# A change to a kernel

A Trainium2 kernel in raw Bass. Each change is traced through the code before it is run; then its result is given, and at the end why.

## The inputs

From the reference program:

~~~python
D_MODEL = 1024
BATCH = 1
SEQ = 1024
DEPTH = 2
DEC_BATCH = 8
DEC_SEQ = 4
PAST_LEN = 8192
PAGE_SIZE = 128
MIX_WIDTH = D_MODEL
MLA_DIM = MIX_WIDTH // 2
RWKV_DIM = MIX_WIDTH // 4
CONV_DIM = MIX_WIDTH - MLA_DIM - RWKV_DIM
MLA_HEADS = 8
MLA_V_DIM = MLA_DIM // MLA_HEADS
MLA_NOPE_DIM = 64
MLA_ROPE_DIM = 32
MLA_Q_RANK = 192
MLA_KV_RANK = 128
ROPE_THETA = 10000.0
ATTN_SCALE = (MLA_NOPE_DIM + MLA_ROPE_DIM) ** -0.5
Q_BLOCK = 128
RWKV_HEAD_DIM = 64
RWKV_HEADS = RWKV_DIM // RWKV_HEAD_DIM
DECAY_LORA = 64
ICLR_LORA = 64
GATE_LORA = 128
GN_EPS = 64e-5
CONV_WIDTH = 3
MLA_PROJ = MLA_Q_RANK + MLA_KV_RANK + MLA_ROPE_DIM
RWKV_PROJ = 3 * RWKV_DIM + DECAY_LORA + ICLR_LORA + GATE_LORA
CONV_PROJ = 3 * CONV_DIM
IN_COLS = MLA_PROJ + RWKV_PROJ + CONV_PROJ
N_GROUPS = 4
EXPERTS_PER_GROUP = 8
N_EXPERTS = N_GROUPS * EXPERTS_PER_GROUP
TOP_K = 2
EXPERT_FF = 256
MOE_BLOCK = 128
ALPHA = (2 * DEPTH) ** 0.25
BETA = (8 * DEPTH) ** -0.25
LN_EPS = 1e-5
RMS_EPS = 1e-6
~~~

The reference program's inputs, by name, type and shape:

~~~text
x_prompt: float32 [1, 1024, 1024]
x_sample: float32 [8, 4, 1024]
cache_ckv: float32 [2, 640, 128, 128]
cache_krope: float32 [2, 640, 128, 32]
state_wkv: float32 [2, 8, 4, 64, 64]
state_shift: float32 [2, 8, 1024]
state_conv: float32 [2, 8, 2, 256]
page_table: int32 [8, 64]
ln_in_g: float32 [1024]
ln_in_b: float32 [1024]
w_in: float32 [2, 1024, 2144]
g_qn: float32 [2, 192]
w_uq: float32 [2, 192, 8, 96]
g_kvn: float32 [2, 128]
w_uk: float32 [2, 128, 8, 64]
w_uv: float32 [2, 128, 8, 64]
mu_shift: float32 [2, 1024]
w0: float32 [2, 256]
w_decay: float32 [2, 64, 256]
a0: float32 [2, 256]
w_iclr: float32 [2, 64, 256]
w_gate_out: float32 [2, 128, 256]
k_k: float32 [2, 256]
k_a: float32 [2, 256]
r_k: float32 [2, 4, 64]
lnx_g: float32 [2, 256]
lnx_b: float32 [2, 256]
conv_w: float32 [2, 3, 256]
w_out: float32 [2, 1024, 1024]
ln1_g: float32 [2, 1024]
ln1_b: float32 [2, 1024]
w_group_router: float32 [2, 1024, 4]
b_group_router: float32 [2, 4]
w_expert_router: float32 [2, 1024, 32]
b_expert_router: float32 [2, 32]
w_exp_gate: float32 [2, 32, 1024, 256]
w_exp_up: float32 [2, 32, 1024, 256]
w_exp_down: float32 [2, 32, 256, 1024]
ln2_g: float32 [2, 1024]
ln2_b: float32 [2, 1024]
~~~

## The kernel

This version passes the check below. Parts that the changes do not touch are left out, as marked.

~~~python
from contextlib import ExitStack
import math
import numpy as np
import concourse.bass as bass
from concourse import mybir
F32 = mybir.dt.float32
I32 = mybir.dt.int32
ACT = mybir.ActivationFunctionType
ALU = mybir.AluOpType
AX = mybir.AxisListType
ds = bass.ds
L, D, P = 2, 1024, 128
SEQ, NB, NT = 1024, 8, 4
NPT = SEQ // P
TILES = NPT + 1
# ... lines 16 to 20 left out
MLA = QR + KR + RR
# ... lines 22 to 27 left out
NE, FF, BLK = 32, 256, 64
# ... lines 29 to 32 left out
SKIP = L * NE * P
# ... lines 34 to 53 left out
C_REV = C_ROWM + NB
C_VALID = C_REV + NE
C_PMOD = C_VALID + TILES
C_MH = C_PMOD + 1
C_OWN, C_TO_A = C_MH + 1, C_MH + 1 + NE
# ... lines 59 to 61 left out
C_QUAD = C_SEG4 + WS
C_END = C_QUAD + 1
NCB = -(-TOK // BLK)
Q_COL, Q_BLK, Q_FIRST = 0, P, P + NCB - 1
Q_TOK = Q_FIRST + NE
Q_END = Q_TOK + 2 * TILES
# ... lines 68 to 78 left out
R_END = 868
# ... lines 80 to 131 left out
        self.sem, self.count, self.made = sem, {}, 0
    def plan(self, stage, steps):
        for s in steps:
            assert (stage, s) not in self.count, (stage, s)
            self.count[stage, s] = len(self.count) + 1
    def at(self, stage, step):
        return self.count[stage, step]
    def mark(self, stage, step):
        self.made += 1
        assert self.count[stage, step] == self.made, (stage, step, self.count[stage, step], self.made)
        return 1
# ... lines 143 to 171 left out
def plan(T):
    heads, three = range(NH), range(3)
    T["dve"].plan("init", ["zero", "idx"])
    for l in range(L + 1):
# ... lines 176 to 198 left out
        for i, j in zip(order, order[1:]):
# ... lines 200 to 203 left out
            if i == NPT:
# ... lines 205 to 207 left out
                for n, side in (("pe_a", PE_S0), ("act_a", ACT_S0), ("dve_a", DVE_S0), ("pool_a", POOL_S0)):
                    for step in side:
                        T[n].plan(("a", l, i if step[0] == "1" else j), [step[1:]])
                continue
            if i:
                for n, own in (("pe_a", PE_A), ("act_a", ACT_A), ("dve_a", DVE_A)):
                    for step in own:
                        T[n].plan(("a", l, i - 1 if step[0] == "1" else i), [step[1:]])
            for n, seam in (("pe_a", PE_SEAM), ("act_a", ACT_SEAM), ("dve_a", DVE_SEAM), ("pool_a", POOL_SEAM)):
                for step in seam:
                    t = i if step[0] == "1" else j
                    if t is not None:
                        T[n].plan(("a", l, t), [step[1:]])
# ... lines 221 to 227 left out
        for i in range(NPT + 1):
            if i:
                two = i > 4
                pts = [[f"pt{h}.0"] + ([f"pt{h}.1"] if two else []) for h in heads]
                if i == NPT:
                    T["pe_b"].plan(("att", l, i - 1), ["s0"])
                    T["pe_b"].plan(("satt", l, i - 1), PE_SATT[-1:])
                T["pe_b"].plan(("att", l, i - 1), ["s0", "s1"][i == NPT:] + sum([pts[h] + ([f"s{h + 2}"] if h + 2 < NH else []) + ([f"pv{h // 2}"] if h % 2 else [])
# ... lines 236 to 238 left out
                else:
                    begun = ["p0", "pt0.0", "p1"] + pts[0][1:] + sum([[f"p{h + 1}"] + pts[h] for h in (1, 2)], [])
                T["act_b"].plan(("att", l, i - 1), begun + sum([([f"p{h + 1}"] if h + 1 < NH else []) + pts[h] for h in range(3, NH)], []) + ["R"])
                T["dve_b"].plan(("att", l, i - 1), [f"s{h}" for h in heads] + ["rden", "a"])
            if i < NPT:
# ... lines 244 to 249 stand in the diff
                T["pe"].plan(("lg", l, n - 1), ["xT"])
# ... lines 251 to 263 stand in the diff
        T["pe"].plan(("moe", l), ["gu0"])
        T["act"].plan(("moe", l), ["gu0"])
        T["dve"].plan(("moe", l), ["xT0", "xT1", "hid0", "xT2"])
        for p in range(NE):
            T["pe"].plan(("moe", l), ([f"dn{p - 1}"] if p else []) + [f"hT{p}"] + ([f"gu{p + 1}"] if p + 1 < NE else []))
            T["act"].plan(("moe", l), ([f"dn{p - 1}"] if p else []) + [f"hT{p}"] + ([f"gu{p + 1}"] if p + 1 < NE else []))
            T["dve"].plan(("moe", l), ([f"yb{p - 1}"] if p else []) + ([f"hid{p + 1}"] if p + 1 < NE else []) + ([f"xT{p + 3}"] if p + 3 < NE else []))
# ... lines 271 to 273 left out
def build(nc, a, o, scratch):
    with ExitStack() as ctx:
        def sem(name):
            return ctx.enter_context(nc.semaphore(name))
        T = {n: Track(sem(n + "_done")) for n in "pe act dve pool pe_a act_a dve_a pool_a pe_b act_b dve_b pe_s act_s dve_s".split()}
        plan(T)
        pe_m, act_m, dve_m, pool_m, pe_a, act_a, dve_a, pool_a, pe_b, act_b, dve_b, pe_s, act_s, dve_s = T.values()
# ... lines 281 to 294 left out
        def sb(name, shape, dt=F32, scope=ctx):
            return scope.enter_context(nc.sbuf_tensor(name, shape, dt))
        cst = sb("cst", [P, C_END])
        ident, ones = cst[:, C_ID:C_ID + P], cst[:, C_ONES:C_ONES + P]
        vec, vech, omu = sb("vec", [P, V_END]), sb("vech", [P, 6]), sb("omu", [P, 8])
        rows = sb("rows", [P, R_END])
        carry, xss, cvss, shp, cvs = sb("carry", [P, 16]), sb("xss", [P, 8, WS]), sb("cvss", [P, 6, WS]), sb("shp", [P, 8, WS]), sb("cvs", [P, 96])
        gates, m8, den, rden, negm = sb("gates", [P, 2, TILES]), sb("m8", [P, 8]), sb("den", [P, 8]), sb("rden", [P, 8]), sb("negm", [P, 8])
# ... lines 303 to 306 left out
        dga = sb("dga", [P, 2 * TILES], I32)
        idall = sb("idall", [P, 4 * NE], I32)
        rowA, offA = sb("rowA", [P, NE], I32), sb("offA", [1, NE], I32)
        erow = sb("erow", [P, 1])
        bns, lnt = sb("bns", [P, 2, 12]), sb("lnt", [P, 2, 4])
        with ExitStack() as s:
            c_a, c_b, c_x, c_h = ([sb(f"c_{n}{u}", [P, D], scope=s) for u in three] for n in "abxh")
# ... lines 314 to 316 left out
            stage, mst = [sb(f"stage{u}", [P, 512], scope=s) for u in range(5)], [sb(f"mst{u}", [P, MLA], scope=s) for u in range(2)]
# ... lines 318 to 340 left out
        with ExitStack() as s:
            w_out = sb("w_out", [P, 8, D], scope=s)
            o_mixT, o_h = ([sb(f"o_{n}{u}", [P, D], scope=s) for u in three] for n in ("mixT", "h"))
            o_x, o_xT, lnr1 = sb("o_x", [P, D], scope=s), sb("o_xT", [P, D], scope=s), sb("lnr1", [P, 2 * D], scope=s)
            wr, lg = sb("wr", [P, 8, 36], scope=s), sb("lg", [P, TILES, 36], scope=s)
            r_t = [sb(f"r_t{k}", [P, 288], scope=s) for k in range(12)]
            r_pos, r_cnt, r_n64 = sb("r_pos", [P, 14 * TILES], scope=s), sb("r_cnt", [P, NE, NCB], scope=s), sb("r_n64", [P, 2 * TILES, NCB - 1], scope=s)
            r_k, r_col = sb("r_k", [P, 2 * TILES, NE], scope=s), sb("r_col", [P, 2 * TILES, P], scope=s)
            r_own, rcst = sb("r_own", [P, 2 * TILES, NE], scope=s), sb("rcst", [P, Q_END], scope=s)
            r_e, r_sum = sb("r_e", [P, 2, TILES * NE], scope=s), sb("r_sum", [P, TILES, NE], scope=s)
            r_who = sb("r_who", [P, NE, NE], scope=s)
            r_part, r_g = sb("r_part", [P, 4 * P], scope=s), sb("r_g", [P, 36 + 5 * TILES], scope=s)
        with ExitStack() as s:
            xb = [sb(f"xb{k}", [P, D], scope=s) for k in range(2)]
# ... lines 355 to 360 left out
        X = [grams[:, 512 * k:512 * k + 512].rearrange("p (h t) -> p h t", h=4) for k in range(10)]
# ... lines 362 to 383 left out
        ps = ctx.enter_context(nc.psum_tensor("ps", [P, 4096], F32))
        pA, pB, pC, pD = (ps[:, 1024 * k:1024 * k + 1024] for k in range(4))
        bank = [ps[:, 512 * k:512 * k + 512] for k in range(8)]
        K, Q = bank[:4], bank[4:]
        K01, K23 = ps[:, 0:1024], ps[:, 1024:2048]
# ... lines 389 to 405 left out
        def _(sp):
# ... lines 407 to 417 left out
            def load_state(l):
                for dst, src in ((vec[:], "vec"), (shp[:].rearrange("p f t -> p (f t)"), "shp"), (cvs[:], "cvs")):
                    sp.dma_start(dst, a[src][l]).then_inc(state_in, 16)
                sp.dma_start(rows[:], a["rows"][l:l + 1].to_broadcast([P, R_END])).then_inc(state_in, 16)
            def load_norm(l):
                if l:
                    sp.wait_ge(act_m.sem, act_m.at(("moe", l - 1), f"dn{NE - 1}"))
# ... lines 425 to 427 left out
                sp.dma_start(lnr[:], a[gb[0]][gb[1]:gb[1] + 1].to_broadcast([P, 2 * D])).then_inc(lnr_in, 16)
# ... lines 429 to 436 left out
            def store_feature(l, g, f):
# ... lines 438 to 440 left out
                sp.dma_start(pd[f * P:f * P + P, LEAD + 512 * g:LEAD + 512 * g + 512], stage[n % 4][:]).then_inc(pd_out[n % 4], 16)
            def store_rows_in(l, t):
                W = P if t < NPT else WS
                sp.wait_ge(act_m.sem, act_m.at(("proj", l), f"M{t}"))
# ... lines 445 to 473 left out
            def store_cache(l, i):
                W = WS if i == NPT else P
                sp.wait_ge(dve_a.sem, dve_a.at(("a", l, i), "rows"))
# ... lines 477 to 498 left out
            def load_w_out(l, k):
                sp.dma_start(w_out[:, k, :], a["w_out"][l][:, D * k:D * k + D]).then_inc(w_out_s[OUT_PLACE[k]], 16)
# ... lines 501 to 512 left out
            def first_experts(l):
# ... lines 514 to 520 left out
                sp.wait_ge(pe_m.sem, pe_m.at(("out", l, TILES - 1), "q1"))
                load_gu(l, 3)
                load_dn(l, 3)
                sp.wait_ge(pe_m.sem, pe_m.at(("lg", l, TILES - 1), "lg"))
# ... lines 525 to 535 left out
            sp.dma_start(cst[:], a["cst"]).then_inc(consts_in, 16)
            sp.dma_start(flat(pidx), a["pidx"]).then_inc(consts_in, 16)
            for l in range(L):
# ... lines 539 to 547 left out
                if l == 0:
                    sp.wait_ge(dve_m.sem, dve_m.at("init", "zero"))
                    for q in range(2):
                        sp.dma_start(mixd[NPT][:, 512 * q:512 * q + 512], stage[4][:]).then_inc(zero_out, 16)
                    sp.dma_start(pd.rearrange("(f p) t -> p f t", p=P)[:, :, 0:LEAD], stage[4][:, 0:NF * LEAD].rearrange("p (f t) -> p f t", f=NF)).then_inc(zero_out, 16)
# ... lines 553 to 586 left out
                sp.dma_start(lnr1[:], a["ln1"][l:l + 1].to_broadcast([P, 2 * D])).then_inc(ln1_in, 16)
                sp.dma_start(flat(wr), a["wr"][l]).then_inc(ln1_in, 16)
                for n, i in enumerate(OUT_ORDER):
                    u = n % 3
                    if n >= 3:
                        sp.wait_ge(pe_m.sem, pe_m.at(("out", l, n - 3), "q1"))
# ... lines 593 to 607 left out
                sp.dma_start(rcst[:], a["rcst"]).then_inc(rcst_in, 16)
# ... lines 609 to 620 left out
        def _(pool):
# ... lines 622 to 624 left out
            def ln_root(stage):
                pool.wait_ge(dve_m.sem, dve_m.at(stage, "v"))
                rsqrt(lnt[:, stage[2] % 2, 2:3], [P, 1]).then_inc(pool_m.sem, pool_m.mark(stage, "rstd"))
# ... lines 628 to 668 left out
            def rows_in(l, p):
                if p >= 2:
                    pool.wait_ge(dve_m.sem, dve_m.at(("moe", l), f"xT{p - 2}"))
                for q in four:
                    pool.indirect_dma_start(xb[p % 2][:, 256 * q:256 * q + 256], None, x_quarters, bass.IndirectOffsetOnAxis(ap=idall[:, NE * q + p:NE * q + p + 1], axis=0),
                                            bounds_check=4 * TOK - 1, oob_is_err=False).then_inc(xb_in[p % 2], 16)
            def fetch(dst, src, row, p, in_):
                pool.indirect_dma_start(dst, None, src, bass.IndirectOffsetOnAxis(ap=row[:, p:p + 1], axis=0),
                                        bounds_check=SKIP - 1, oob_is_err=False).then_inc(in_, 16)
            w_gu, w_dn = (a[w].rearrange("e p n -> (e p) n") for w in ("w_gu", "w_dn"))
            def guA(l, p):
                if p >= A_SLOTS:
                    pool.wait_ge(pe_m.sem, pe_m.at(("moe", l), f"gu{p - A_SLOTS}"))
                fetch(wA[p % A_SLOTS][:, 0:4096], w_gu, rowA, p, guA_in[p % A_SLOTS])
            def dnA(l, p):
                if p >= A_SLOTS:
                    pool.wait_ge(pe_m.sem, pe_m.at(("moe", l), f"dn{p - A_SLOTS}"))
                fetch(wA[p % A_SLOTS][:, 4096:SLOT], w_dn, rowA, p, dnA_in[p % A_SLOTS])
            def gather(l, t):
                if t >= 3:
                    pool.wait_ge(dve_m.sem, dve_m.at(("norm", l, t - 3), "v"))
                for k, c in enumerate((c_a, c_b)):
                    pool.indirect_dma_start(c[t % 3][:], None, ybd[:], bass.IndirectOffsetOnAxis(ap=dga[:, TILES * k + t:TILES * k + t + 1], axis=0)).then_inc(ya_in[t % 3], 16)
            for t in range(TILES):
                ln_root(("norm", 0, t))
            for l in range(L):
# ... lines 695 to 700 left out
                for i in range(NPT):
                    later_pages(l, i)
                    if i + 1 < NPT:
                        row_root(l, i + 1)
                        first_pages(l, i + 1)
                        key_root(l, i + 1)
# ... lines 707 to 712 stand in the diff
                pool.wait_ge(dve_m.sem, dve_m.at(("route", l), "rows"))
                guA(l, 0)
                rows_in(l, 1)
                guA(l, 1)
                dnA(l, 0)
                for p in range(2, NE):
# ... lines 719 to 730 left out
        def _(pe):
            def tr(out, in_, w=P):
                s = w if isinstance(w, slice) else slice(0, w)
# ... lines 734 to 736 left out
            def transposed_rows(l, t):
                W = P if t < NPT else WS
                pe.wait_ge(dve_m.sem, dve_m.at(("norm", l, t), "x"))
                if t >= 2:
                    pe.wait_ge(act_m.sem, act_m.at(("proj", l), f"h{t - 2}"))
                elif l:
                    pe.wait_ge(act_m.sem, act_m.at(("moe", l - 1), f"dn{NE - 1}"))
# ... lines 744 to 747 left out
            def feature(l, g, f):
                n = g * NF + f
                if n >= 2:
                    g2, f2 = divmod(n - 2, NF)
                    evicted = dve_m if f2 < 8 else act_m
                    pe.wait_ge(evicted.sem, evicted.at(("proj", l), f"F{g2}.{f2}"))
                if f == 0:
                    pe.wait_ge(act_m.sem, act_m.at(("proj", l), f"h{4 * g + 3}"))
# ... lines 756 to 760 left out
            def latent_rows(l, t):
                if t >= 2:
                    pe.wait_ge(act_m.sem, act_m.at(("proj", l), f"M{t - 2}"))
# ... lines 764 to 768 left out
                if t < 4:
                    pe.wait_ge(act_m.sem, act_m.at(("proj", l), f"h{t}"))
# ... lines 771 to 774 left out
            def sample_features(l):
                pe.wait_ge(act_m.sem, act_m.at(("proj", l), "h8"))
                pe.wait_ge(act_m.sem, act_m.at(("proj", l), f"F1.{NF - 2}"))
# ... lines 778 to 782 left out
            def sample_features_T(l):
                pe.wait_ge(act_m.sem, act_m.at(("proj", l), "Ft"))
# ... lines 785 to 815 left out
            class Tile:
# ... lines 817 to 825 left out
                def done(self, m, step):
                    m.then_inc(pe_a.sem, pe_a.mark(self.k, step))
# ... lines 828 to 852 left out
                def mlaT(self):
                    W = self.W
                    out = Q[0] if self.seam else K[0]
                    pe.wait_ge(dve_a.sem, dve_a.at(self.k, "rows"))
                    if self.i == 0:
                        pe.wait_ge(act_a.sem, act_a.at(("a", self.l, NPT), "wt"))
                    elif self.seam:
                        pe.wait_ge(dve_b.sem, dve_b.at(("satt", self.l, self.i - 1), "s3"))
# ... lines 861 to 965 left out
                def sq(self, r):
# ... lines 967 to 972 left out
                    x, xT = (gD, gDT) if r % 2 == 0 else (gX, gXT)
# ... lines 974 to 1072 left out
                def mixT(self):
                    W = self.W
                    pe.wait_ge(dve_a.sem, dve_a.at(self.k, "yn"))
                    last = self.i + 1 == NPT
# ... lines 1077 to 1082 left out
            class Att:
                def __init__(self, l, i):
                    self.l, self.i, self.k, self.nk = l, i, ("att", l, i), i + 1
                def done(self, m, step):
                    m.then_inc(pe_b.sem, pe_b.mark(self.k, step))
# ... lines 1088 to 1134 left out
            class Sample:
# ... lines 1136 to 1138 left out
                def done(self, m, step):
                    m.then_inc(pe_b.sem, pe_b.mark(self.k, step))
# ... lines 1141 to 1181 left out
            class Nothing:
# ... lines 1183 to 1192 left out
                def q(self):
                    pe.wait_ge(dve_b.sem, dve_b.at(("satt", self.att.l, NB - 1), "s3"))
# ... lines 1195 to 1323 left out
            class Output:
# ... lines 1325 to 1344 left out
                    if k == 7:
                        m.then_inc(pe_m.sem, pe_m.mark(("out", l, n), f"q{q}"))
                    if r == 15 and n:
                        self.logits(n - 1)
                    self.at += 1
                def products(self, count):
# ... lines 1351 to 1371 stand in the diff
                k = ("sfin", l)
                out = Output(l)
                def done(m, step):
                    m.then_inc(pe_s.sem, pe_s.mark(k, step))
                out.products(2)
                t.s(1)
# ... lines 1378 to 1407 left out
                rank, chosen, before = Q[0], r_t[4], flat(r_sum)
                pe.wait_ge(dve_m.sem, dve_m.at(("route", l), "E6"))
                mm(rank[:, 0:7 * NE], cst[:, C_LT:C_LT + P], chosen[:, 0:7 * NE], True, False)
# ... lines 1411 to 1413 left out
                pe.wait_ge(dve_m.sem, dve_m.at(("route", l), "E7"))
                mm(rank[:, 8 * NE:9 * NE], cst[:, C_LT:C_LT + P], chosen[:, 8 * NE:9 * NE], True, False)
                mm(rank[:, 8 * NE:9 * NE], ones, before[:, 8 * NE:9 * NE], False, True)
                mm(rank[:, 7 * NE:8 * NE], ones, before[:, 7 * NE:8 * NE], True, False)
                mm(Q[1][:, 64:64 + NE], ones, before[:, 7 * NE:8 * NE], True, False)
                pe.wait_ge(dve_m.sem, dve_m.at(("route", l), "E8"))
                mm(rank[:, 7 * NE:8 * NE], cst[:, C_LT:C_LT + P], chosen[:, 7 * NE:8 * NE], False, True)
                mm(Q[1][:, 64:64 + NE], ones, chosen[:, 7 * NE:8 * NE], False, True).then_inc(pe_m.sem, pe_m.mark(("route", l), "rank"))
                for c in range(2 * TILES):
                    g = 32 * (c % 4)
                    if c in (0, 8):
                        pe.wait_ge(dve_m.sem, dve_m.at(("route", l), f"oh{c // 8}"))
                    m = mm(Q[2][g:g + 32, 0:P], r_own[:, c, :], r_col[:, c, :], c < 4, c >= 2 * TILES - 4)
                m.then_inc(pe_m.sem, pe_m.mark(("route", l), "part"))
                pe.wait_ge(dve_m.sem, dve_m.at(("route", l), "part"))
                for q in four:
                    m = mm(Q[3][:, 32 * q:32 * q + 32], r_part[:, P * q:P * q + P], cst[:, C_SEL4:C_SEL4 + 32], True, True)
                m.then_inc(pe_m.sem, pe_m.mark(("route", l), "ids"))
            def experts(l):
# ... lines 1433 to 1435 left out
                def gu(p, at):
                    pe.wait_ge(dve_m.sem, dve_m.at(k, f"xT{p}"))
# ... lines 1438 to 1449 left out
                def dn(p, at):
                    pe.wait_ge(act_m.sem, act_m.at(k, f"hT{p}"))
                    if p:
                        pe.wait_ge(act_m.sem, act_m.at(k, f"dn{p - 1}"))
# ... lines 1454 to 1462 left out
                pe.wait_ge(dve_m.sem, dve_m.at(("route", l), "rows"))
# ... lines 1464 to 1484 left out
        def _(act):
            def cp(out, in_):
                return act.activation(out, in_, ACT.Copy)
# ... lines 1488 to 1492 left out
            def scaled(l, t):
                act.wait_ge(x_in[t % 3], 16 * (l * 3 + t // 3 - 1))
                act.activation(c_x[t % 3][:], c_x[t % 3][:], ACT.Copy, scale=ALPHA).then_inc(act_m.sem, act_m.mark(("norm", l, t), "ax"))
# ... lines 1496 to 1500 left out
            def transposed_rows(l, t):
# ... lines 1502 to 1507 left out
                m.then_inc(act_m.sem, act_m.mark(("proj", l), f"h{t}"))
            def conv_feature(l, g, f):
# ... lines 1510 to 1512 left out
                cp(stage[n % 4][:], bank[4 + n % 2]).then_inc(act_m.sem, act_m.mark(("proj", l), f"F{g}.{f}"))
            def latent_rows(l, t):
# ... lines 1515 to 1517 left out
                cp(mst[t % 2][:W], bank[6 + t % 2][:W, 0:MLA]).then_inc(act_m.sem, act_m.mark(("proj", l), f"M{t}"))
            def sample_features(l):
# ... lines 1520 to 1524 left out
                m.then_inc(act_m.sem, act_m.mark(("proj", l), "Ft"))
            def sample_features_T(l):
# ... lines 1527 to 1532 left out
                cp(cvss[:, 4:6], v3(bank[3], 2, WS)).then_inc(act_m.sem, act_m.mark(("proj", l), "Fs"))
# ... lines 1534 to 1578 left out
            class Tile:
# ... lines 1580 to 1587 left out
                def done(self, m, step):
                    m.then_inc(act_a.sem, act_a.mark(self.k, step))
# ... lines 1590 to 1704 left out
            class Att:
                def __init__(self, l, i):
                    self.l, self.i, self.k, self.nk = l, i, ("att", l, i), i + 1
                def done(self, m, step):
                    m.then_inc(act_b.sem, act_b.mark(self.k, step))
# ... lines 1710 to 1723 left out
            class Sample:
                def __init__(self, l, b):
                    self.l, self.b, self.k = l, b, ("satt", l, b)
                def done(self, m, step):
                    m.then_inc(act_b.sem, act_b.mark(self.k, step))
# ... lines 1729 to 1852 left out
                b.keys(13)
                b.keys(14)
                b.keys(15)
                seam(y, b)
            class Output:
                def __init__(self, l):
# ... lines 1859 to 1868 stand in the diff
                    cp(lg[:, i, :], K[2][:, 0:36]).then_inc(act_m.sem, act_m.mark(("out", l, n), "lg"))
                def upto(self, made):
                    while self.at < 2 * TILES:
                        n, q = divmod(self.at, 2)
                        if made < 16 * n + (32 if q else 29):
                            break
# ... lines 1875 to 1900 left out
            def output(l):
                k = ("route", l)
                act.wait_ge(dve_m.sem, dve_m.at(k, "E8"))
                act.activation(r_g[:, 0:36], r_g[:, 0:36], ACT.Exp).then_inc(act_m.sem, act_m.mark(k, "e1"))
                act.activation(r_g[:, 72:81], r_g[:, 72:81], ACT.Exp).then_inc(act_m.sem, act_m.mark(k, "e2"))
            def experts(l):
                k = ("moe", l)
                def gu(p):
                    act.wait_ge(pe_m.sem, pe_m.at(k, f"gu{p}"))
                    act.activation(gt[:], pB[:, 0:256], ACT.Tanh, scale=0.5).then_inc(act_m.sem, act_m.mark(k, f"gu{p}"))
                def hT(p):
                    act.wait_ge(pe_m.sem, pe_m.at(k, f"hT{p}"))
                    cp(hidT[:], pC[:, 0:256]).then_inc(act_m.sem, act_m.mark(k, f"hT{p}"))
                def dn(p):
                    act.wait_ge(pe_m.sem, pe_m.at(k, f"dn{p}"))
                    act.wait_ge(yb_out, 16 * (l * NE + p))
                    cp(yb[:, 512:1024], pD[:, 512:1024]).then_inc(act_m.sem, act_m.mark(k, f"dn{p}"))
                def store(p):
                    act.wait_ge(dve_m.sem, dve_m.at(k, f"yb{p}"))
                    act.wait_ge(act_m.sem, act_m.at(k, f"dn{p}"))
# ... lines 1921 to 1952 left out
        def _(dve):
            def tt(out, x, y, op):
                return dve.tensor_tensor(out, x, y, op)
            def variance(stage, x):
                u = stage[2] % 2
                for q in range(2):
                    dve.bn_stats(bns[:, u, 6 * q:6 * q + 6], x[:, 512 * q:512 * q + 512])
                dve.drain()
                dve.bn_aggr(lnt[:, u, 0:2], bns[:, u, :])
                dve.drain()
                dve.tensor_scalar(lnt[:, u, 2:3], lnt[:, u, 1:2], 1e-5, None, ALU.add).then_inc(dve_m.sem, dve_m.mark(stage, "v"))
            def normalized(stage, x, out, g):
                u = stage[2] % 2
# ... lines 1966 to 1971 stand in the diff
                u = t % 3
                if t == 0:
                    dve.wait_ge(lnr_in, 16 * (l + 1))
                dve.wait_ge(y_out[u], 16 * (3 * l + t // 3))
                if l < L and t >= 3:
                    dve.wait_ge(pe_m.sem, pe_m.at(("proj", l), f"h{t - 3}"))
                normalized(("norm", l, t), x_rows(l, t), c_h[u], lnr)
            def norm_v(l, t):
# ... lines 1980 to 1982 left out
                else:
                    dve.wait_ge(ya_in[u], 32 * (3 * (l - 1) + t // 3 + 1))
                    dve.wait_ge(act_m.sem, act_m.at(("norm", l, t), "ax"))
                    for k, c in enumerate((c_a, c_b)):
                        dve.scalar_tensor_tensor(c_x[u][:], c[u][:], gates[:, k, t:t + 1], c_x[u][:], ALU.mult, ALU.add)
# ... lines 1988 to 1995 left out
            def shift_feature(l, g, f):
                n = g * NF + f
                src, dst = bank[4 + n % 2], stage[n % 4]
# ... lines 1999 to 2007 left out
            def sample_features(l):
                dve.wait_ge(act_m.sem, act_m.at(("proj", l), "Fs"))
# ... lines 2010 to 2046 left out
            class Tile:
# ... lines 2048 to 2055 left out
                def done(self, m, step):
                    m.then_inc(dve_a.sem, dve_a.mark(self.k, step))
# ... lines 2058 to 2072 left out
                def rows(self):
# ... lines 2074 to 2266 left out
                def conv_sample(self):
# ... lines 2268 to 2270 left out
                    s4 = cvs[:].rearrange("p (f b t) -> p f b t", f=2, b=NB)
# ... lines 2272 to 2346 left out
            class Att:
# ... lines 2348 to 2358 left out
                def rden(self):
                    dve.wait_ge(act_b.sem, act_b.at(self.k, f"p{NH - 1}"))
                    dve.reciprocal(rden[:], den[:]).then_inc(dve_b.sem, dve_b.mark(self.k, "rden"))
                def a(self):
                    dve.wait_ge(act_b.sem, act_b.at(self.k, "R"))
                    dve.wait_ge(mixA_out, 16 * (self.l * NPT + self.i))
                    tt(mixA[:].rearrange("p f t -> p (f t)"), Q[3], R_sb, ALU.mult).then_inc(dve_b.sem, dve_b.mark(self.k, "a"))
# ... lines 2366 to 2417 left out
            class Nothing:
# ... lines 2419 to 2426 left out
                def rows(self):
# ... lines 2428 to 2564 left out
            def choose(l, m, n, step=None):
# ... lines 2566 to 2569 left out
                best, one, two, last = (s[:, TILES * k + i:TILES * k + i + w] for k in range(4))
                apart = s[:, TILES * 4 + i:TILES * 4 + i + w]
                g4, oh4 = (x[:, 4 * i:4 * (i + w)].rearrange("p (i g) -> p i g", g=4) for x in (r_g, r_t[2]))
# ... lines 2573 to 2584 left out
                dve.wait_ge(act_m.sem, act_m.at(("out", l, n - 1), "lg"))
# ... lines 2586 to 2596 left out
                dve.tensor_reduce(one, el, AX.X, ALU.max)
# ... lines 2598 to 2601 left out
                dve.tensor_reduce(two, w1, AX.X, ALU.max)
# ... lines 2603 to 2605 left out
                if i == NPT:
                    valid = cst[:, C_VALID + i:C_VALID + i + 1]
# ... lines 2608 to 2613 left out
                for j in range(m, min(n, TILES - 1)):
                    dve.drain()
                    done = tt(r_sum[:, OUT_ORDER[j + 1], :], r_sum[:, OUT_ORDER[j], :], r_t[4][:, NE * OUT_ORDER[j]:NE * OUT_ORDER[j] + NE], ALU.add)
                if step:
                    done.then_inc(dve_m.sem, dve_m.mark(("route", l), step))
            class Output:
                def __init__(self, l):
                    self.l, self.at = l, 0
                def residual(self, n, q):
# ... lines 2623 to 2626 left out
                    s = slice(512 * q, 512 * q + 512)
                    dve.scalar_tensor_tensor(o_h[u][:, s], o_h[u][:, s], ALPHA, K[q], ALU.mult, ALU.add)\
                        .then_inc(dve_m.sem, dve_m.mark(("out", l, n), f"h{q}"))
                def norm(self, n):
# ... lines 2631 to 2636 left out
                    if n:
                        dve.wait_ge(pe_m.sem, pe_m.at(("lg", l, n - 1), "xT"))
                    normalized(("out", l, n), o_h[u], o_x, lnr1)
                def upto(self, made):
                    while self.at < 2 * TILES and 8 * self.at + 8 <= made:
                        n, q = divmod(self.at, 2)
# ... lines 2643 to 2650 stand in the diff
            def last_slot(l, w, t):
                k = ("sfin", l)
                out = Output(l)
                def done(m, step):
                    m.then_inc(dve_s.sem, dve_s.mark(k, step))
                def across(x):
# ... lines 2657 to 2659 left out
                def spread(x):
                    return x.unsqueeze(1).to_broadcast([8, 4, 32])
# ... lines 2662 to 2666 left out
                dve.tensor_reduce(sfm[:, 32:64], across(total), AX.X, ALU.add)
                dve.drain()
                dve.reciprocal(sfm[:, 32:64], sfm[:, 32:64])
# ... lines 2670 to 2674 left out
                done(tt(selw[:], cst[:, C_SEL4:C_SEL4 + 32].unsqueeze(1).to_broadcast([P, NB, 32]), bc(K[3][:, 256:264], [P, NB, 32]), ALU.mult), "sel")
# ... lines 2676 to 2684 left out
                t.rden()
                out.upto(4 + 8 * (LAST1 + LAST2))
                t.a()
                out.upto(16 * TILES)
            def route(l):
                k_ = ("route", l)
# ... lines 2691 to 2698 stand in the diff
                k_of, n64, base, late, col, page, left = (r_pos[:, 2 * TILES * k:2 * TILES * k + 2 * TILES] for k in range(7))
                spots = r_e[:].rearrange("p k (i e) -> p (k i) e", e=NE)
                wide, blocks = [P, 2 * TILES, NE], rcst[:, Q_BLK:Q_BLK + NCB - 1]
                def by_expert(x):
                    return x.unsqueeze(1).to_broadcast(wide)
                dve.wait_ge(pe_m.sem, pe_m.at(k_, "rank"))
                tt(r_k[:].rearrange("p (k i) e -> p k i e", k=2), r_e[:].rearrange("p k (i e) -> p k i e", e=NE),
                   Q[0][:, 0:TILES * NE].rearrange("p (i e) -> p i e", i=TILES).unsqueeze(1).to_broadcast([P, 2, TILES, NE]), ALU.mult)
                tt(r_cnt[:, :, 0:NCB - 2], bc(total, [P, NE, NCB - 2]), blocks[:, 1:].unsqueeze(1).to_broadcast([P, NE, NCB - 2]), ALU.is_gt)
                dve.drain()
                dve.tensor_reduce(k_of, r_k[:], AX.X, ALU.add)
                dve.tensor_reduce(more, r_cnt[:, :, 0:NCB - 2], AX.X, ALU.add)
                dve.tensor_scalar(free, total, float(BLK), None, ALU.is_le)
                dve.drain()
                tt(r_n64[:], bc(k_of, [P, 2 * TILES, NCB - 1]), blocks.unsqueeze(1).to_broadcast([P, 2 * TILES, NCB - 1]), ALU.is_ge)
                dve.tensor_tensor_scan(till, ones[:, 0:NE], more, 0.0, ALU.mult, ALU.add)
                dve.tensor_tensor_scan(nth, ones[:, 0:NE], free, 0.0, ALU.mult, ALU.add)
                dve.drain()
                dve.tensor_reduce(n64, r_n64[:], AX.X, ALU.add)
                tt(before, till, more, ALU.subtract)
                tt(spot, nth, free, ALU.mult)
                dve.drain()
                tt(r_k[:], spots, by_expert(before), ALU.mult)
                dve.tensor_scalar(spot, spot, 1.0, None, ALU.add)
                dve.tensor_scalar(late, n64, 2.0, None, ALU.is_ge)
                dve.scalar_tensor_tensor(col, n64, -float(BLK), k_of, ALU.mult, ALU.add)
                dve.tensor_scalar(page, n64, 0.0, float(BLK), ALU.is_equal, ALU.mult)
                dve.drain()
                dve.tensor_reduce(base, r_k[:], AX.X, ALU.add)
                tt(col, col, page, ALU.add)
# ... lines 2729 to 2731 left out
                tt(spots, spots, bc(left, wide), ALU.mult)
# ... lines 2733 to 2735 left out
                tt(r_k[:], by_expert(spot), bc(base, wide), ALU.is_equal)
                dve.drain()
                tt(spots, spots, r_k[:], ALU.add)
                dve.drain()
                tt(r_own[:], spots, bc(rcst[:, Q_TOK:Q_END], wide), ALU.mult)
                for k, (c, e) in enumerate(((0, 8), (8, 2 * TILES))):
# ... lines 2742 to 2747 stand in the diff
                dve.tensor_reduce(s0, g4, AX.X, ALU.add)
                dve.tensor_scalar(s1, s4, 1.0, None, ALU.add)
                dve.drain()
                tt(s0, s0, s1, ALU.mult)
                dve.drain()
                dve.reciprocal(s2, s0)
                dve.drain()
# ... lines 2755 to 2780 stand in the diff
                    dve.wait_ge(act_m.sem, act_m.at(k, f"gu{p}"))
                    dve.scalar_tensor_tensor(gt[:], gt[:], 1.0, pB[:, 0:256], ALU.add, ALU.mult)
                    dve.drain()
                    dve.scalar_tensor_tensor(hid[:], gt[:], 0.5, pB[:, 256:512], ALU.mult, ALU.mult).then_inc(dve_m.sem, dve_m.mark(k, step))
                def rows_of(p):
                    dve.wait_ge(pe_m.sem, pe_m.at(k, f"dn{p}"))
                    dve.wait_ge(yb_out, 16 * (l * NE + p))
                    dve.tensor_copy(yb[:, 0:512], pD[:, 0:512]).then_inc(dve_m.sem, dve_m.mark(k, f"yb{p}"))
                def xT(p):
# ... lines 2790 to 2792 left out
                    dve.transpose(xbT[p % 2][:].rearrange("p (c i t) -> p i c t", c=8, i=4), xb[p % 2][:].rearrange("p (i c t) -> p i c t", c=8, i=4)).then_inc(dve_m.sem, dve_m.mark(k, f"xT{p}"))
                xT(0)
                xT(1)
                hidden(0, "hid0")
                xT(2)
                for p in range(NE):
# ... lines 2799 to 2802 left out
                    if p + 3 < NE:
                        xT(p + 3)
                rows_of(NE - 1)
            dve.memset(stage[4][:], 0.0).then_inc(dve_m.sem, dve_m.mark("init", "zero"))
# ... lines 2807 to 2809 left out
            dve.tensor_copy(erow[:], cst[:, C_ROW:C_ROW + 1])
            dve.drain()
            dve.tensor_scalar(flat_idx, flat_idx, cst[:, C_PMOD:C_PMOD + 1], None, ALU.add).then_inc(dve_m.sem, dve_m.mark("init", "idx"))
            for l in range(L):
# ... lines 2814 to 2819 left out
                route(l)
# ... lines 2821 to 2825 left out
def layout(I):
    g = {k: np.asarray(v) for k, v in I.items()}
    A = {}
    x = np.zeros((TILES * P, D), np.float32)
# ... lines 2830 to 2905 left out
~~~

## The check

Each version is built for the chip and then run in the instruction-level simulator with its race detector on. The run must end, and the outputs must be finite and agree with the reference within bounds. A version can fail by a data race, a semaphore race, a deadlock, NaN or inf, wrong values, a read of memory that it has not written, or a refusal by the build. The simulator fills memory that was never written with NaN and refuses most reads of bytes that still belong to an earlier tile. The race detector takes semaphore waits and drains, with what follows from them, as order. Queue order serves between TensorE's matmuls and transposes, except in the row-tile case below; on another engine it does not order a compute instruction's write after an earlier compute instruction's read, whatever the distance. It also counts as data races, when nothing orders them, two engines on one PSUM bank and 32-partition quadrant, reads included; two matmuls from different row tiles of one tiling mode into one bank and quadrant; and two Pool instructions in which different Q7 cores both read or both write the same 16 partitions, the cores being counted from each operand's start partition. A wait on an engine's compute instruction covers its earlier compute instructions. Most reads of SBUF or PSUM bytes last written under another tensor's name are refused, padding included.

## Change 1, to the kernel above

~~~diff
--- before.py
+++ after.py
@@ -244,6 +244,7 @@
                 T["pe_b"].plan(("satt", l, i), PE_SATT if i + 1 < NPT else PE_SATT[:-1])
                 T["act_b"].plan(("satt", l, i), ACT_SATT)
                 T["dve_b"].plan(("satt", l, i), DVE_SATT)
+        last = TILES - 1
         for n in range(TILES):
             T["pe"].plan(("out", l, n), ["q0"])
             if n:
@@ -251,13 +252,14 @@
             T["pe"].plan(("out", l, n), ["q1"])
             if n:
                 T["pe"].plan(("lg", l, n - 1), ["lg"])
-            T["act"].plan(("out", l, n), ["xT", "lg"])
+            T["act"].plan(("out", l, n), (["xT0"] if n == last else []) + ["xT", "lg"])
             T["dve"].plan(("out", l, n), ["h0"])
             if n == TILES - 1:
                 T["dve"].plan(("route", l), ["E6"])
-            T["dve"].plan(("out", l, n), ["h1", "v", "x"])
+            T["dve"].plan(("out", l, n), ["h1", "v"] + (["x0"] if n == last else []) + ["x"])
             T["pool"].plan(("out", l, n), ["rstd"])
-        T["pe"].plan(("lg", l, NPT), ["xT", "lg"])
+        T["pool"].plan(("route", l), ["clear"])
+        T["pe"].plan(("lg", l, last), ["xT0", "xT", "lg"])
         T["pe"].plan(("route", l), ["rank", "part", "ids"])
         T["act"].plan(("route", l), ["e1", "e2"])
         T["dve"].plan(("route", l), ["E7", "E8", "oh0", "oh1", "part", "ids", "rows"])
@@ -707,6 +709,10 @@
                     head_root(l, i)
                 for i in range(TILES):
                     ln_root(("out", l, i))
+                pool.wait_ge(pe_m.sem, pe_m.at(("out", l, TILES - 1), "q1"))
+                pool.memset(xb[0][:], 0.0)
+                pool.memset(xb[1][:], 0.0).then_inc(pool_m.sem, pool_m.mark(("route", l), "clear"))
+                pool.wait_ge(pool_m.sem, pool_m.at(("route", l), "clear"))
                 pool.wait_ge(dve_m.sem, dve_m.at(("route", l), "ids"))
                 pool.wait_ge(x_out, 16 * TILES * (l + 1))
                 rows_in(l, 0)
@@ -1351,21 +1357,26 @@
                     for _ in range(min(count, 16 * TILES - self.at)):
                         self.product()
                 def turned(self, n):
-                    l = self.l
-                    pe.wait_ge(dve_m.sem, dve_m.at(("out", l, n), "x"))
+                    l, last = self.l, n == TILES - 1
+                    pe.wait_ge(dve_m.sem, dve_m.at(("out", l, n), "x0" if last else "x"))
                     if n:
                         pe.wait_ge(act_m.sem, act_m.at(("out", l, n - 1), "lg"))
                     else:
                         pe.wait_ge(act_s.sem, act_s.at(("sfin", l), "a"))
                     for k in range(8):
+                        if last and k == 4:
+                            m.then_inc(pe_m.sem, pe_m.mark(("lg", l, n), "xT0"))
+                            pe.wait_ge(dve_m.sem, dve_m.at(("out", l, n), "x"))
                         m = tr(K23[:, k * P:k * P + P], o_x[:, k * P:k * P + P])
                     m.then_inc(pe_m.sem, pe_m.mark(("lg", l, n), "xT"))
                 def logits(self, n):
-                    l = self.l
-                    pe.wait_ge(act_m.sem, act_m.at(("out", l, n), "xT"))
+                    l, last = self.l, n == TILES - 1
+                    pe.wait_ge(act_m.sem, act_m.at(("out", l, n), "xT0" if last else "xT"))
                     if n == 0:
                         pe.wait_ge(ln1_in, 32 * (l + 1))
                     for k in range(8):
+                        if last and k == 4:
+                            pe.wait_ge(act_m.sem, act_m.at(("out", l, n), "xT"))
                         m = mm(K[2][:, 0:36], o_xT[:, k * P:k * P + P], wr[:, k, :], k == 0, k == 7)
                     m.then_inc(pe_m.sem, pe_m.mark(("lg", l, n), "lg"))
             def last_slot(l, w, t):
@@ -1859,10 +1870,15 @@
                     self.l, self.at = l, 0
                 def turned(self, n):
                     l, i = self.l, OUT_ORDER[n]
+                    if n == TILES - 1:
+                        for q, step in enumerate(("xT0", "xT")):
+                            act.wait_ge(pe_m.sem, pe_m.at(("lg", l, n), step))
+                            cp(o_xT[:, 512 * q:512 * q + 512], K[2 + q]).then_inc(act_m.sem, act_m.mark(("out", l, n), step))
                     act.wait_ge(dve_m.sem, dve_m.at(("out", l, n), "x"))
                     act.dma_start(xd[i * P:i * P + P], o_x[:]).then_inc(x_out, 16)
-                    act.wait_ge(pe_m.sem, pe_m.at(("lg", l, n), "xT"))
-                    cp(o_xT[:], K23).then_inc(act_m.sem, act_m.mark(("out", l, n), "xT"))
+                    if n < TILES - 1:
+                        act.wait_ge(pe_m.sem, pe_m.at(("lg", l, n), "xT"))
+                        cp(o_xT[:], K23).then_inc(act_m.sem, act_m.mark(("out", l, n), "xT"))
                 def logits(self, n):
                     l, i = self.l, OUT_ORDER[n]
                     act.wait_ge(pe_m.sem, pe_m.at(("lg", l, n), "lg"))
@@ -1966,6 +1982,12 @@
                 dve.wait_ge(pool_m.sem, pool_m.at(stage, "rstd"))
                 dve.scalar_tensor_tensor(out[:], x[:], lnt[:, u, 0:1], g[:, 0:D], ALU.subtract, ALU.mult)
                 dve.drain()
+                if stage[0] == "out" and stage[2] == TILES - 1:
+                    for q, step in enumerate(("x0", "x")):
+                        s = slice(512 * q, 512 * q + 512)
+                        dve.scalar_tensor_tensor(out[:, s], out[:, s], lnt[:, u, 2:3], g[:, D + 512 * q:D + 512 * q + 512], ALU.mult, ALU.add)\
+                            .then_inc(dve_m.sem, dve_m.mark(stage, step))
+                    return
                 dve.scalar_tensor_tensor(out[:], out[:], lnt[:, u, 2:3], g[:, D:2 * D], ALU.mult, ALU.add)\
                     .then_inc(dve_m.sem, dve_m.mark(stage, "x"))
             def norm_x(l, t):
@@ -2643,8 +2665,10 @@
                         self.residual(n, q)
                         if (n, q) == (5, 0):
                             choose(self.l, 0, 4)
+                        if (n, q) == (7, 0):
+                            choose(self.l, 4, 6)
                         if (n, q) == (8, 0):
-                            choose(self.l, 4, 7, "E6")
+                            choose(self.l, 6, 7, "E6")
                         if q:
                             self.norm(n)
                         self.at += 1
@@ -2691,8 +2715,6 @@
                 total = Q[1][:, 64:64 + NE]
                 choose(l, 7, 8, "E7")
                 choose(l, 8, 9, "E8")
-                dve.memset(xb[0][:], 0.0)
-                dve.memset(xb[1][:], 0.0)
                 dve.wait_ge(rcst_in, 16 * (l + 1))
                 more, till, free, nth = (r_t[10][:, NE * k:NE * k + NE] for k in range(4))
                 before, spot = (r_t[11][:, NE * k:NE * k + NE] for k in range(2))
@@ -2742,6 +2764,27 @@
                     tt(r_col[:, c:e, :], bc(col[:, c:e], [P, e - c, P]), rcst[:, Q_COL:Q_COL + P].unsqueeze(1).to_broadcast([P, e - c, P]), ALU.is_equal)\
                         .then_inc(dve_m.sem, dve_m.mark(k_, f"oh{k}"))
                 tt(r_who[:], till.unsqueeze(1).to_broadcast([P, NE, NE]), bc(nth, [P, NE, NE]), ALU.is_lt)
+                dve.wait_ge(pe_m.sem, pe_m.at(k_, "part"))
+                dve.tensor_copy(r_part[:].rearrange("p (q r t) -> p q r t", q=4, r=4), Q[2][:, 0:P].rearrange("p (q t) -> p q t", q=4).unsqueeze(2).to_broadcast([P, 4, 4, 32])).then_inc(dve_m.sem, dve_m.mark(k_, "part"))
+                tt(r_k[:], spots, by_expert(rcst[:, Q_FIRST:Q_FIRST + NE]), ALU.mult)
+                who, has = (r_t[9][:, NE * k:NE * k + NE] for k in range(2))
+                dve.drain()
+                dve.tensor_reduce(who, r_who[:], AX.X, ALU.add)
+                dve.tensor_scalar(has, nth, till[:, NE - 1:NE], None, ALU.is_le)
+                dve.drain()
+                dve.wait_ge(pe_m.sem, pe_m.at(k_, "ids"))
+                dve.tensor_scalar(idall[:], Q[3][:, 0:4 * NE], 4.0, cst[:, C_QUAD:C_QUAD + 1], ALU.mult, ALU.add).then_inc(dve_m.sem, dve_m.mark(k_, "ids"))
+                dve.tensor_reduce(page, r_k[:], AX.X, ALU.add)
+                tt(has, has, free, ALU.mult)
+                dve.scalar_tensor_tensor(who, who, float(P), erow[:].to_broadcast([P, NE]), ALU.mult, ALU.add)
+                dve.drain()
+                tt(dga[:], page, col, ALU.add)
+                tt(nth, has, cst[:, C_TO_A:C_TO_A + NE], ALU.mult)
+                dve.tensor_scalar(has, has, -float(SKIP), float(SKIP), ALU.mult, ALU.add)
+                dve.tensor_scalar(erow[:], erow[:], float(NE * P), None, ALU.add)
+                dve.drain()
+                tt(offA[:], nth[0:1], cst[0:1, C_OWN:C_OWN + NE], ALU.add)
+                tt(rowA[:], who, has, ALU.add).then_inc(dve_m.sem, dve_m.mark(k_, "rows"))
                 g4 = r_g[:, 0:36].rearrange("p (i g) -> p i g", g=4)
                 s0, s1, s2, s3, s4 = (r_g[:, 36 + 9 * k:45 + 9 * k] for k in range(5))
                 dve.wait_ge(act_m.sem, act_m.at(k_, "e2"))
@@ -2755,26 +2798,6 @@
                 tt(gates[:, 0, :], s2, cst[:, C_VALID:C_VALID + TILES], ALU.mult)
                 dve.drain()
                 tt(gates[:, 1, :], gates[:, 0, :], s4, ALU.mult)
-                dve.wait_ge(pe_m.sem, pe_m.at(k_, "part"))
-                dve.tensor_copy(r_part[:].rearrange("p (q r t) -> p q r t", q=4, r=4), Q[2][:, 0:P].rearrange("p (q t) -> p q t", q=4).unsqueeze(2).to_broadcast([P, 4, 4, 32])).then_inc(dve_m.sem, dve_m.mark(k_, "part"))
-                tt(r_k[:], spots, by_expert(rcst[:, Q_FIRST:Q_FIRST + NE]), ALU.mult)
-                who, has = (r_t[9][:, NE * k:NE * k + NE] for k in range(2))
-                dve.tensor_reduce(who, r_who[:], AX.X, ALU.add)
-                dve.tensor_scalar(has, nth, till[:, NE - 1:NE], None, ALU.is_le)
-                dve.drain()
-                dve.wait_ge(pe_m.sem, pe_m.at(k_, "ids"))
-                dve.tensor_scalar(idall[:], Q[3][:, 0:4 * NE], 4.0, cst[:, C_QUAD:C_QUAD + 1], ALU.mult, ALU.add).then_inc(dve_m.sem, dve_m.mark(k_, "ids"))
-                dve.tensor_reduce(page, r_k[:], AX.X, ALU.add)
-                tt(has, has, free, ALU.mult)
-                dve.scalar_tensor_tensor(who, who, float(P), erow[:].to_broadcast([P, NE]), ALU.mult, ALU.add)
-                dve.drain()
-                tt(dga[:], page, col, ALU.add)
-                tt(nth, has, cst[:, C_TO_A:C_TO_A + NE], ALU.mult)
-                dve.tensor_scalar(has, has, -float(SKIP), float(SKIP), ALU.mult, ALU.add)
-                dve.tensor_scalar(erow[:], erow[:], float(NE * P), None, ALU.add)
-                dve.drain()
-                tt(offA[:], nth[0:1], cst[0:1, C_OWN:C_OWN + NE], ALU.add)
-                tt(rowA[:], who, has, ALU.add).then_inc(dve_m.sem, dve_m.mark(k_, "rows"))
             def experts(l):
                 k = ("moe", l)
                 def hidden(p, step):
~~~

### Trace

**Step 1, the hunks.**
- Plan: `act` gains `xT0` and `dve` gains `x0` for out 8; `pool` gains `("route", l) clear`; `pe` lg 8 becomes `xT0, xT, lg`.
- Pool: two memsets of `xb[0]`, `xb[1]` after the last `q1`, then a wait on itself.
- PE `turned`/`logits`: n = 8 is split at k = 4, over K[2], K[3] and `o_xT` halves.
- ACT `turned`: two half copies at n = 8, with the `xd` store after them.
- DVE `normalized`: two halves for out 8.
- DVE `Output.upto`: `choose(4, 7)` becomes `choose(4, 6)` at (7,0) and `choose(6, 7)` at (8,0).
- `route`: the DVE memsets go; the `part`/`ids`/`rows` block moves ahead of the gates arithmetic, with one added drain.

**Step 2, counts.** DVE for n = 8 marks h0, E6, h1, v, x0, x; the plan lists the same. ACT marks xT0, xT, then lg. PE marks xT0 on the k = 3 transpose, xT on k = 7, then lg. Pool marks rstd for 0 to 8, then clear, matching the plan. In route, DVE still makes E7, E8, oh0, oh1, part, ids, rows; the gates block marks nothing. No assertion is met.

**Step 3, the split transpose.** Is there a PSUM bank conflict? `K23` is columns 1024 to 2047; k = 0..3 write 1024 to 1535 (K[2]) and k = 4..7 write K[3]. ACT reads `K[2 + q]` with q = 0 after `xT0`, while PE writes K[3]. The logits write `K[2][:, 0:36]` after ACT's `xT0`, when ACT has left K[2] and may be reading K[3]. Those are different banks. The matmul at k = 4 reads `o_xT[:, 512:]` only after ACT's `xT`. ACT overwrites `o_xT` after its wait for PE's `xT0`, issued after lg 7. No unordered pair appears here.

**Step 4, the DVE halves.** The drain before the two halves orders them after the subtract. They write columns 0:512 and 512:1024, and the biases `g[:, 1024:1536]` and `g[:, 1536:2048]` fit `lnr1` of 2048. PE reads the first half after `x0` and the second after `x`. The store waits for `x`, so it sees both.

**Step 5, choose.** Could (7,0) deadlock? `choose(4, 6)` waits for ACT's lg 5. PE issues logits(5) at r = 15 of n = 6, before the products of n = 7, and turned(5) needs x of 5, already made. The lag of two matches `choose(0, 4)` at (5,0). The `r_sum` loop makes j = 4, 5, then j = 6: the same chain, with a drain before each add. `step=None` skips the increment. E6 lands on the last add. The slice lines for the temporaries are partly left out, but `i` and `w` select disjoint columns where printed.

**Step 6, the memset on Pool.** `xb` heads the scope that follows `w_out`'s. Its 8192 bytes fall in the first quarter of the 32768 bytes of `w_out`, if the scopes share a base. Pool waits for `q1` of the last output, hence for all reads of `w_out`, and through PE for its loads. Both memsets start at partition 0, so each Q7 core keeps its own partitions. The GPSIMD page of the Trainium skill requires a semaphore where completion matters; `pool.wait_ge(pool_m.sem, ... "clear")` precedes the row gathers. Out-of-bounds rows keep what `xb` held, for p = 0 and 1 the zeros, as before. Memset on SBUF is legal for Pool.

**Step 7, the DVE order without the memsets.** Does `tt(r_k...)` read `r_e` too early? E8 goes to PE, and DVE waits for `rank`, which covers it. `r_who` is written ahead of the moved block, then comes `dve.drain()`, then it is reduced. `r_k` was last read by `tt(spots, spots, r_k)` ahead of a drain. `nth` is rewritten after drains that follow its readers. The values of `idall`, `dga`, `offA` and `rowA` do not depend on the gates.

**Step 8, what `rows` used to cover.** Before the change, the gates arithmetic preceded `rows`, so a wait for `rows` also covered every access to `r_g`. Now `tt(rowA[:], who, has, ALU.add)` increments, and afterwards DVE reads `g4` and `s4` and writes and reads `s0`, `s1` and `s2` in `r_g`. `r_g` is in the scope with `w_out`; the scope opened after it reuses those bytes. Pool runs:
`pool.wait_ge(... "rows")`, `guA(l, 0)`, `rows_in(l, 1)`, `guA(l, 1)`, `dnA(l, 0)`.
For p = 0, 1 `guA` has no other wait when p < A_SLOTS. Its DMA fills `wA[p][:, 0:4096]`, 16 KiB a partition.

**Step 9, does an A slot reach `r_g`?** Sizes: `w_out` 32768; o_mixT and o_h 24576; o_x, o_xT, lnr1 16384; wr and lg 2448; r_t 13824. That is 90000. With NCB = 17 (taking TOK as 1056) the rest up to `r_part` adds 28032, putting `r_g` near 118032 to 118356. A SLOT holding gu and dn is 6144 floats, 24 KiB, if dn takes 2048. The early loads show where own-expert slots can lie: `load_gu(l, 3)` waits only for `q1`, so it fits over `w_out` and `o_mixT`; whatever is loaded before that must lie above the live routing tensors. What covers the routing tensors must be loaded after routing, and the printed candidates are the A slots, which wait for `rows`. The declaration of `wA` and its order against small buffers is left out, so this placement is inferred.

**Step 10, is there another order?** After `rows`, DVE waits for ACT's `e2` and does several drained steps. No wait by Pool refers to them; the next DVE mark after them is `xT0`. If columns 0:4096 of `wA[0]` or `wA[1]` include `r_g`, the fetch and these accesses are unordered. `gates` itself is in the outer scope and only DVE reads it, so it is safe.

**Step 11, weighing.** The split pipeline, the new counts and the Pool clear all close. The remaining fault is the gates block, left behind `rows`: its scratch `r_g` is in reused bytes that Pool's weight fetch may overwrite. The detector would report that as a data race whatever the timing. The doubt is the unseen placement of `wA`; should `r_g` fall under a buffer written only after `xT0`, the version passes. The forecast leans to the race.

Verdict before the run: it fails with a data race (chance of passing: 46 in 100).

### Result

The version passed the check. It also gave the right result on a Trainium2 chip.

## Why change 1 passed

A near version failed with a data race:

~~~text
RaceCondition: Single-core race (core 0)
READ(r_who) without proper synchronization with prior op WRITE(r_who) which is DVE instruction #1781, but this READ is only synchronized with DVE instructions through #1780.
Prior Instruction I-30090 : DVE TensorTensor out=[dt.float32@r_who_set:[[1024, 128], [1, 1024]]] in=[dt.float32@r_t10_set+32:[[288, 128], [0, 32], [1, 32]], dt.float32@r_t10_set+96:[[288, 128], [1, 32], [0, 32]]] op=AluOpType.is_lt 
Current Instruction I-30094 : DVE TensorReduce out=[dt.float32@r_t9_set:[[288, 128], [1, 32]]] in=[dt.float32@r_who_set:[[1024, 128], [32, 32], [1, 32]]] op=AluOpType.add axis=AxisListType.X 
~~~

From that version to this one:

~~~diff
--- before.py
+++ after.py
@@ -2769,4 +2769,5 @@
                 tt(r_k[:], spots, by_expert(rcst[:, Q_FIRST:Q_FIRST + NE]), ALU.mult)
                 who, has = (r_t[9][:, NE * k:NE * k + NE] for k in range(2))
+                dve.drain()
                 dve.tensor_reduce(who, r_who[:], AX.X, ALU.add)
                 dve.tensor_scalar(has, nth, till[:, NE - 1:NE], None, ALU.is_le)
~~~

Moving the `part`/`ids`/`rows` block ahead of the gates arithmetic most easily breaks the order between the write `tt(r_who[:], till...)` and `dve.tensor_reduce(who, r_who[:], AX.X, ALU.add)`. In the kernel before the change, the gates block stood between them, and its `dve.drain()` lines ordered the pair. After the move only the wait for `part`, the copy into `r_part` and the product into `r_k` stand between.

The wait does not help. PE reached `part` after waiting for `oh0` and `oh1`, and the `r_who` write comes after `oh1` without an increment. The message fits: the read is ordered through #1780, likely the `oh1` instruction, while the write is #1781. It names the pair, I-30090 and I-30094.

The single differing line, `dve.drain()` before the reduce, closes it. The deciding rule is the check's statement that waits and drains give order, confirmed by the message. The VectorE page says the flush after each op does not make a same-engine read-after-write safe, but it also measured that one intervening op removes the staleness. Two ops intervene here, so harm on a chip from the near version is unsettled (not run).

The trace in hindsight. Step 7 visited the deciding place and closed it with the right line, though without saying that the removed protection was the gates block's drains. The forecast went wrong in steps 8 to 10. Step 8 said that "the scope opened after it reuses those bytes", and step 9 turned that into an A slot over `r_g`.

The arithmetic to 118032 recounts correctly, but it places only `r_g`, not `wA`. That what covers the routing tensors "must be loaded after routing" does not show that anything covers them at that height. Nothing printed gives `wA` an address, so steps 8 and 10 established a lost ordering but no shared bytes, and no conflict followed. The same printed lines supported only a conditional risk, which step 11 ranked above the closed checks.

The passing version does leave `r_g` accesses behind `rows`, yet the detector reported no race there. Likely no unordered access shares those bytes.

To carry over. When a block is moved past others on VectorE, list each write and read pair whose only `dve.drain()` was inside the block that no longer lies between them. Between float32 accesses to SBUF by VectorE and by a DMA, as here, a lost ordering is a race only once both accesses are shown to touch the same bytes.
